# A change to a kernel

A Trainium2 kernel in Tile for eight cores. Each change is traced through the code before it is run; then its result is given, and at the end why.

## The inputs

From the reference program:

~~~python
D_MODEL = 1024
BATCH = 1
SEQ = 512
DEPTH = 1
CHUNK = 64
MIX_WIDTH = D_MODEL
HEAD_DIM = 64
ATTN_WIDTH = MIX_WIDTH // 2
RWKV_WIDTH = MIX_WIDTH - ATTN_WIDTH
ATTN_Q_HEADS = ATTN_WIDTH // HEAD_DIM
ATTN_KV_HEADS = 2
ATTN_GROUP = ATTN_Q_HEADS // ATTN_KV_HEADS
WINDOW = 128
WINDOW_CHUNKS = WINDOW // CHUNK
ROPE_THETA = 10000.0
RWKV_HEADS = RWKV_WIDTH // HEAD_DIM
RWKV_N = HEAD_DIM
D_DECAY_LORA = 32
D_AAA_LORA = 32
D_GATE_LORA = 96
D_FF = 2816
NORM_EPS = 1e-5
RWKV_GN_EPS = 64e-5
MASK_VALUE = -1e30
Q_COLS = ATTN_Q_HEADS * HEAD_DIM
KV_COLS = ATTN_KV_HEADS * HEAD_DIM
ATTN_COLS = Q_COLS + 2 * KV_COLS
RWKV_R_END = RWKV_WIDTH
RWKV_K_END = 2 * RWKV_WIDTH
RWKV_V_END = 3 * RWKV_WIDTH
RWKV_W_END = RWKV_V_END + D_DECAY_LORA
RWKV_A_END = RWKV_W_END + D_AAA_LORA
RWKV_COLS = RWKV_A_END + D_GATE_LORA
IN_COLS = ATTN_COLS + RWKV_COLS
kernel_name = "hymba_swa_sink_rwkv7_macaron"
~~~

The reference program's inputs, by name, type and shape, before any split over the cores:

~~~text
x: bfloat16 [1, 512, 1024]
ffn1_norm: bfloat16 [1024]
ffn1_w_gate: bfloat16 [1024, 2816]
ffn1_w_up: bfloat16 [1024, 2816]
ffn1_w_down: bfloat16 [2816, 1024]
mix_norm: bfloat16 [1024]
w_in: bfloat16 [1024, 2464]
attn_sinks: bfloat16 [8]
rwkv_shift_mu: bfloat16 [1696]
rwkv_w0: bfloat16 [512]
rwkv_w2: bfloat16 [32, 512]
rwkv_a0: bfloat16 [512]
rwkv_a2: bfloat16 [32, 512]
rwkv_g2: bfloat16 [96, 512]
rwkv_k_k: bfloat16 [512]
rwkv_k_a: bfloat16 [512]
rwkv_r_k: bfloat16 [8, 64]
rwkv_ln_w: bfloat16 [512]
rwkv_ln_b: bfloat16 [512]
w_out: bfloat16 [1024, 1024]
ffn2_norm: bfloat16 [1024]
ffn2_w_gate: bfloat16 [1024, 2816]
ffn2_w_up: bfloat16 [1024, 2816]
ffn2_w_down: bfloat16 [2816, 1024]
final_norm: bfloat16 [1024]
~~~

## The kernel

This version passes the check below. Parts that the changes do not touch are left out, as marked.

~~~python
import math
from contextlib import ExitStack
import ml_dtypes
import numpy as np
import concourse.bass as bass
from concourse import mybir
BF = mybir.dt.bfloat16
F32 = mybir.dt.float32
I32 = mybir.dt.int32
ALU = mybir.AluOpType
ACTF = mybir.ActivationFunctionType
AX = ("core_a", "core_b", "hbm")
# ... lines 13 to 38 left out
def _consts():
    p = np.arange(128)
    ident = np.eye(128, dtype=np.float32)
    sel = (p[:, None] % 16 == np.arange(16)[None, :]).astype(np.float32)
    same = (p[:, None] // 64) == (p[None, :] // 64)
    strict = ((p[:, None] < p[None, :]) & same).astype(np.float32)
    incl = ((p[:, None] <= p[None, :]) & same).astype(np.float32)
    ones = np.ones((128, 128), np.float32)
    blk2 = (p[:, None] // 64 == np.arange(2)[None, :]).astype(np.float32)
    id64 = (p[:, None] % 64 == np.arange(64)[None, :]).astype(np.float32)
    cb = np.concatenate([sel, 0.25 * sel, strict, incl, ones, blk2, id64], axis=1)
    pos = np.arange(512, dtype=np.float32)
    inv = (np.float32(10000.0) ** (-np.arange(0, 64, 2, dtype=np.float32) / np.float32(64))).astype(np.float32)
    ang = (pos[:, None] * inv[None, :]).astype(np.float32)
    cos, sin = np.cos(ang), np.sin(ang)
    cos2 = np.concatenate([cos, cos], 1).T
# ... lines 55 to 64 stand in the diff
    V, S, T, P, SY = nc.vector, nc.scalar, nc.tensor, nc.gpsimd, nc.sync
    id_np, cb_np, cf_np = _consts()
# ... lines 67 to 69 left out
    hi = np.float32(np.float32(1e-5 * D).astype(ml_dtypes.bfloat16))
    ep_np = np.stack([np.full(32, hi), np.full(32, np.float32(1e-5 * D) - hi)]).astype(ml_dtypes.bfloat16)
# ... lines 72 to 74 left out
    ) as pp:
        def wt(shape, dt, name, tag=None):
            return wp.tile(shape, dt, name=name, tag=tag or name)
        def st(shape, dt, name, bufs=2):
            return ap.tile(shape, dt, name=name, tag=name, bufs=bufs)
        def pmm(shape=(128, 512), dt=F32):
            return pp.tile(list(shape), dt, name="pmm", tag="mm", bufs=2)
        def ptt(shape, dt=F32):
            return pp.tile(list(shape), dt, name="ptt", tag="t", bufs=1)
        def pss_(h, shape, dt=F32):
            return pp.tile(list(shape), dt, name="ps%d" % h, tag="s%d" % h, bufs=2)
        def pz(shape, dt=F32):
            return pp.tile(list(shape), dt, name="pz", tag="z", bufs=1)
        cb = wt([128, cb_np.shape[1]], BF, "cb")
        cf = wt([128, cf_np.shape[1]], F32, "cf")
# ... lines 90 to 93 left out
        prm = wt([48, 128], BF, "prm")
        pr1 = wt([8, 128], BF, "pr1")
        ident = wt([128, 128], BF, "ident")
        wrkv = wt([128, 8, 3, 64], BF, "wrkv")
        wlo = wt([128, 8, 160], BF, "wlo")
        wqkv = wt([128, 8, 384], BF, "wqkv")
        lor = wt([128, 2, 128], BF, "lor")
        g2 = wt([96, 64], BF, "g2")
        lnw, lnb = wt([128, 64], BF, "lnw"), wt([128, 64], BF, "lnb")
# ... lines 103 to 107 left out
        S.dma_start(out=ident[:], in_=id_d[:])
        SY.dma_start(out=xt[:, 0], in_=x3[0:128])
        SY.dma_start(out=xt[:, 1], in_=x3[128:256])
        S.dma_start(out=pr1[:], in_=ins["ffn1_norm"].rearrange("(a b) -> a b", b=128))
# ... lines 112 to 116 left out
        def load_down(dst, src):
            SY.dma_start(out=dst[:, 0:2], in_=src[0:256].rearrange("(o p) f -> p o f", p=128))
            SY.dma_start(out=dst[0:96, 2], in_=src[256:352])
        SY.dma_start(out=xt[:, 2], in_=x3[256:384])
        SY.dma_start(out=xt[:, 3], in_=x3[384:512])
        load_down(wd1, ins["ffn1_w_down"])
        SY.dma_start(out=cb[:], in_=cb_d[:])
        V.memset(prm[:], 0.0)
        mu = ins["rwkv_shift_mu"]
        mu3 = mu[0:1536].rearrange("(a c) -> a c", a=3)
        SY.dma_start(out=prm[32:35, 0:64], in_=mu3[:, bass.ds(pid * 64, 64)])
        xv = x3.rearrange("(i t) d -> i t d", i=4)
        SY.dma_start(out=xo[:], in_=xv[:, bass.ds(pid * 16, 16)])
        w_in = ins["w_in"].rearrange("(o p) f -> p o f", p=128)
        w_r = w_in[:, :, 768:2304].rearrange("p o (j c) -> p o j c", j=3)
        SY.dma_start(out=wlo[:], in_=w_in[:, :, 2304:2464])
        for j in range(3):
            SY.dma_start(out=wrkv[:, :, j], in_=w_r[:, :, j, bass.ds(pid * 64, 64)])
        SY.dma_start(out=wqkv[:, :, 0:64], in_=w_in[:, :, bass.ds(pid * 64, 64)])
# ... lines 136 to 148 stand in the diff
        SY.dma_start(out=g2[:], in_=ins["rwkv_g2"][:])
        SY.dma_start(out=snk[:], in_=ins["attn_sinks"][:].partition_broadcast(128))
        SY.dma_start(out=lnw[:], in_=ins["rwkv_ln_w"][:].partition_broadcast(128))
# ... lines 152 to 164 stand in the diff
        P.memset(mhalf[:], -0.5)
        epsd = wt([2, 32], BF, "epsd")
        P.dma_start(out=epsd[:], in_=ep_d[:])
        onesf = wt([128, 128], F32, "onesf")
        P.memset(onesf[:], 1.0)
# ... lines 170 to 179 left out
        ) as cc:
            sems = list(cc.sems)
            def exchange(out, src, **kw):
# ... lines 183 to 188 stand in the diff
            V.tensor_copy(g1[:], pp1[:])
            h0 = wt([128, 8, 512], BF, "h0")
# ... lines 191 to 194 left out
            def x_load(i):
                pt, pb = pss_(0, [128, 5, 128], BF), pss_(1, [128, 3, 128], BF)
                for k in range(8):
                    T.transpose(pt[:, k] if k < 5 else pb[:, k - 5], xt[:, i, 128 * k : 128 * k + 128], ident[:])
                tk = slice(128 * i, 128 * i + 128)
                V.tensor_tensor(
                    out=h0[:, 0:5, tk],
                    in0=pt[:, 0:5],
                    in1=g1[:, 0:5].unsqueeze(2).broadcast_to([128, 5, 128]),
# ... lines 204 to 234 left out
            def params():
                V.tensor_copy(prm[32:41, 64:128], prm[32:41, 0:64])
                pps = ptt([128, 48], BF)
                T.transpose(pps[:], prm[:], ident[0:48, 0:48])
                V.tensor_copy(par[:], pps[:])
                V.tensor_scalar(out=par[:, 0:24], in0=pps[:, 0:24], scalar1=12.0, scalar2=None, op0=ALU.mult)
                V.tensor_scalar(out=par2[:, 0:2], in0=par[:, 36:38], scalar1=0.5, scalar2=None, op0=ALU.mult)
                V.tensor_scalar(out=par2[:, 2:3], in0=par[:, 39:40], scalar1=0.5, scalar2=None, op0=ALU.mult)
                V.tensor_scalar(
                    out=par2[:, 3:4], in0=par[:, 39:40], scalar1=-1.0, scalar2=1.0, op0=ALU.mult, op1=ALU.add
                )
                V.tensor_scalar(out=par2[:, 4:5], in0=par[:, 38:39], scalar1=-0.5, scalar2=None, op0=ALU.mult)
                V.tensor_scalar(
                    out=par2[:, 5:10], in0=par[:, 32:37], scalar1=-1.0, scalar2=1.0, op0=ALU.mult, op1=ALU.add
                )
                V.tensor_scalar(
                    out=par2[:, 10:11], in0=par[:, 41:42], scalar1=-1.0, scalar2=1.0, op0=ALU.mult, op1=ALU.add
                )
# ... lines 253 to 264 left out
            kk_p, rk_p = par[:, 38:39], par[:, 40:41]
            w0h, a0h, kah, kac, kkn = (par2[:, n : n + 1] for n in range(5))
# ... lines 267 to 269 left out
            def x_own():
                pxo = ptt([128, 8, 64], BF)
                for k in range(8):
                    T.transpose(pxo[:, k], xo[:, 128 * k : 128 * k + 128], ident[0:64, 0:64])
                S.copy(
# ... lines 275 to 277 left out
            def partial(i, lhs, rhs, rc, scale=None, ph=1):
                part = st([128, D], BF, "part", bufs=3)
                for n in range(2):
                    ps = pss_(ph, [128, 512])
                    for j, (l, r) in enumerate(zip(lhs, rhs)):
                        T.matmul(ps[:], lhsT=l, rhs=r[:, 512 * n : 512 * n + 512], start=j == 0, stop=j == len(lhs) - 1)
# ... lines 284 to 290 stand in the diff
                        V.tensor_copy(dst, ps[:])
                        yield
                    else:
                        V.tensor_scalar(out=dst, in0=ps[:], scalar1=scale, scalar2=None, op0=ALU.mult)
# ... lines 295 to 297 left out
            def ffn(h, rhs, wg, wu, wd, rc, norm=None, wait=None):
                H = st([128, 3, 256], BF, "H")
                pss, heads = [], {}
                split = (0, 4, 8) if norm is not None and h == 0 else (0, 8)
                def gate_up(m, k0, k1):
                    o, n = MT[m]
                    for gu, w in enumerate((wg, wu)):
                        for k in range(k0, k1):
                            first = k == 0 and gu == 0
                            with ExitStack() as es:
                                if not first:
                                    es.enter_context(tc.issue_after(heads[m].ins))
                                mm = T.matmul(
# ... lines 311 to 315 left out
                                    skip_group_check=True,
# ... lines 317 to 343 left out
                if len(split) == 3:
                    pss.extend((pmm([128, 2, 256]), pmm([128, 2, 256]), pz([128, 2, 256])))
                    for a, b in zip(split[:-1], split[1:]):
                        for m in range(3):
# ... lines 348 to 361 left out
                                yield
# ... lines 363 to 370 stand in the diff
                    for m in range(3):
                        pss.append(pmm([128, 2, 256]) if m < 2 else pz([128, 2, 256]))
# ... lines 373 to 378 left out
                        if m == 0 and wait is not None:
# ... lines 380 to 400 left out
            def reduce_norm(h, rc, sel, n, gain, hdst, out_dt_name):
# ... lines 402 to 432 left out
                V.scalar_tensor_tensor(out=a[:], in0=a[:], scalar=-10.0 / 3.0, in1=a[:], op0=ALU.add, op1=ALU.mult)
                yield
                V.scalar_tensor_tensor(out=r[:], in0=a[:], scalar=5.0, in1=r[:], op0=ALU.add, op1=ALU.mult)
                yield
                hs = st([128, 8, 2, 16], BF, "hs")
                V.tensor_tensor(
                    out=hs[:].rearrange("p k i q -> p k (i q)"),
                    in0=xg[:],
                    in1=r[:].unsqueeze(1).broadcast_to([128, 8, 32]),
# ... lines 442 to 444 left out
                if hdst is not None:
# ... lines 446 to 448 left out
                return hs
# ... lines 450 to 455 stand in the diff
            vm = wt([128, 5, 64], BF, "vm")
# ... lines 457 to 470 stand in the diff
            def proj(h, dst, w):
                for k in range(8):
                    for i in range(2):
                        T.matmul(dst[64 * i : 64 * i + 64], lhsT=w[:, k], rhs=ha[h][:, :, k, i, :], start=k == 0, stop=k == 7)
            def mix(h):
                pra, prb = pmm([128, 2, 128]), pmm([128, 2, 128])
# ... lines 477 to 480 left out
                def pj(j):
                    proj(h, prs[j], wrkv[:, :, j] if j < 3 else wlo[:, :, 0:64])
                def shift(js, outs_):
                    for j in js:
                        S.activation(out=mu_a[:, j, 1:129], in_=prs[j], func=ACTF.Copy, scale=mus[j])
# ... lines 486 to 508 left out
                yield from shift((3, 1), (("wa_", BF), ("k_", F32)))
# ... lines 510 to 513 left out
                yield from shift((0, 2), (("r_", F32), ("v_", BF)))
                r_, v_ = xsh[0], xsh[2]
                yield 1.4
                z = pss_(h, [128, 2, 128])
# ... lines 518 to 522 left out
                thw, tha = st([128, 128], F32, "thw"), st([128, 128], F32, "tha")
                S.activation(out=thw[:], in_=z[:, 0], func=ACTF.Tanh, scale=0.5, bias=w0h)
# ... lines 525 to 548 stand in the diff
                ei = st([128, 128], F32, "ei")
                S.activation(
                    out=ei[:].rearrange("p (c t) -> p c t", c=2), in_=cu[:, :, 1:65], func=ACTF.Exp, scale=CDEC
                )
                yield
# ... lines 554 to 562 stand in the diff
                yield
# ... lines 564 to 674 stand in the diff
                    stop=False,
                    skip_group_check=True,
# ... lines 677 to 687 stand in the diff
                            T.matmul(pl[:, 1], lhsT=lp[i][0], rhs=lp[i][1], start=True, stop=True)
                            if lv < 4:
                                T.matmul(pl[:, 0], lhsT=lp[i][1], rhs=lp[i][0], start=True, stop=True)
                            yield
                            nl = st([128, 2, 128], BF, "lp%d" % i)
                            lo = 0 if lv < 4 else 1
# ... lines 694 to 721 stand in the diff
                    for i in range(2):
                        T.matmul(
                            pm1[64 * i : 64 * i + 64, c], lhsT=zf[:, i, 0], rhs=bt[h][:, i, c], start=True, stop=True
# ... lines 725 to 727 left out
                for c in range(2):
                    V.scalar_tensor_tensor(
# ... lines 730 to 745 stand in the diff
                    i, c = n // 2, n % 2
                    ib = slice(64 * i, 64 * i + 64)
                    ob = slice(64, 128) if n in (1, 2) else slice(0, 64)
                    states.append(s_in)
                    if h == 1 and n == 3:
                        break
                    pst = pss_(h, [128, 64])
                    T.matmul(pst[ob], lhsT=bt[h][:, i, c], rhs=zf[:, i, 1], start=True, stop=False)
                    T.matmul(pst[ob], lhsT=kt[h][:, i, c], rhs=vt[:, i], start=False, stop=s_in is None)
                    if s_in is not None:
                        T.matmul(pst[ob], lhsT=m1[ib, c], rhs=s_in[ib], start=False, stop=True)
# ... lines 757 to 759 left out
                    St[0] = s_out
# ... lines 761 to 787 stand in the diff
                                skip_group_check=True,
# ... lines 789 to 792 left out
                    V.bn_stats(bs[:], py[:])
# ... lines 794 to 797 left out
                V.tensor_scalar(out=rs[:], in0=mv[:, :, 1], scalar1=64e-5, scalar2=None, op0=ALU.add)
                yield
                P.tensor_tensor(out=rs[:], in0=rs[:], in1=mhalf[:], op=ALU.pow)
                yield
                for i in range(2):
                    V.scalar_tensor_tensor(
                        out=yn[:, i], in0=pys[i][:], scalar=mv[:, i, 0:1], in1=gates[h][1][:, i], op0=ALU.subtract, op1=ALU.mult
                    )
                    yield
                for i in range(2):
                    V.scalar_tensor_tensor(
# ... lines 809 to 820 stand in the diff
                    T.matmul(
# ... lines 822 to 830 left out
                S.activation(out=mu_g[:, 1:257], in_=pg[0:96], func=ACTF.Copy, scale=mugd)
# ... lines 832 to 847 left out
                for i in range(2):
                    T.matmul(pgg[:, i], lhsT=sg[:, 128 * i : 128 * i + 128], rhs=g2h[:], start=True, stop=False)
                    T.matmul(pgg[:, i], lhsT=ones[0:96], rhs=g2h[:], start=False, stop=True)
                yield
                gg = st([128, 2, 64], F32, "gg")
                gates[h] = [gg, None]
                S.copy(gg[:], pgg[:])
                yield
                lg = st([128, 2, 64], F32, "lg")
                gates[h][1] = lg
                P.tensor_tensor(out=lg[:], in0=gg[:], in1=lnw[:].unsqueeze(1).broadcast_to([128, 2, 64]), op=ALU.mult)
                yield
            def attn(h):
                pq = pmm([128, 2, 2, 128])
                for a in range(2):
                    for s in range(2):
                        o = 128 * a + 64 * s
# ... lines 865 to 891 stand in the diff
                for a in range(2):
                    for i in range(2):
                        for s in range(2):
                            T.matmul(
                                pqk[0:64, a, i],
                                lhsT=ident[:, 64 * i : 64 * i + 64],
# ... lines 898 to 902 left out
                S.copy(
# ... lines 904 to 907 left out
                psc = ptt([128, 2, 128])
# ... lines 909 to 935 left out
                mx, nm = st([128, 2], F32, "mx"), st([128, 2], F32, "nm")
# ... lines 937 to 941 left out
                for i in range(2):
                    S.activation(
# ... lines 944 to 946 left out
                        scale=0.125,
# ... lines 948 to 985 left out
            def final(h):
                hs = yield from reduce_norm(h, rc2, sel4, 2, gl, None, "y")
                pfs = [pss_(h, [32, 512], BF) for _ in range(2)]
                for k in range(8):
                    T.transpose(
                        pfs[k // 4][:, 128 * (k % 4) : 128 * (k % 4) + 128],
                        hs[:, k].rearrange("p i q -> p (i q)"),
                        ident[:],
# ... lines 994 to 997 left out
                S.copy(ys[:, 0:512], pfs[0][:])
# ... lines 999 to 1003 left out
                SY.dma_start(
# ... lines 1005 to 1008 left out
                return lambda k: h0[:, k, 256 * h : 256 * h + 256]
# ... lines 1010 to 1015 stand in the diff
                yield
                yield 0.1
            def load2():
# ... lines 1019 to 1021 left out
                SY.dma_start(out=wg2[:], in_=ins["ffn2_w_gate"].rearrange("(o p) f -> p o f", p=128))
                load_down(wd2, ins["ffn2_w_down"])
                SY.dma_start(out=wu2[:], in_=ins["ffn2_w_up"].rearrange("(o p) f -> p o f", p=128))
                yield 0.1
            def run(jobs):
                end, clock, live, hold = {}, {}, {}, {}
                todo = dict(jobs)
                while todo or live:
                    for name in list(todo):
                        deps, make = todo[name]
                        if all(d in end for d, _ in deps):
# ... lines 1033 to 1035 left out
                    name = min((n for n in live if hold.get(n) is None or hold[n] in end), key=lambda n: clock[n])
                    if hold.get(name) is not None:
                        clock[name] = max(clock[name], end[hold.pop(name)])
                        continue
# ... lines 1040 to 1046 stand in the diff
                            end[name + dt] = clock[name]
# ... lines 1048 to 1059 stand in the diff
            x_sq(1)
            jobs = {
# ... lines 1062 to 1064 left out
                "n0": ((("f10", 1.2), ("setup", 0.0)), lambda: reduce_norm(0, rc1, sel4, 0, gm, ha[0], "a")),
                "load2": ((("n1", 2.0),), load2),
# ... lines 1067 to 1076 stand in the diff
                "b1": ((("o1", 2.0),), lambda: reduce_norm(1, rco, sel1, 1, gf, hb[1], "b")),
                "f20": ((("b0", 1.0),), lambda: ffn(0, r2(0), wg2, wu2, wd2, rc2)),
# ... lines 1079 to 1081 left out
            }
            wd2 = wt([128, 3, D], BF, "wd2", "xt")
# ... lines 1084 to 1087 stand in the diff
~~~

## The check

Each version is built for the chip and then run in the instruction-level simulator with its race detector on. The run must end, and the outputs must be finite and agree with the reference within bounds. A version can fail by a data race, a semaphore race, a deadlock, NaN or inf, wrong values, a read of memory that it has not written, or a refusal by the build. The simulator fills memory that was never written with NaN and refuses most reads of bytes that still belong to an earlier tile. Tile gives a tile its slot at its first write; tiles of one tag take their slots in the order in which the code first writes them, while other ready work may be reordered; a deadlock over slots is found when the kernel is built.

## Change 1, to the kernel above

~~~diff
--- before.py
+++ after.py
@@ -55,10 +55,7 @@
     sin2 = np.concatenate([-sin, sin], 1).T
     cs = np.stack([cos2, sin2], 1).reshape(64, 2, 2, 2, 128).transpose(2, 3, 0, 1, 4)
     cs = cs.transpose(1, 2, 0, 3, 4).reshape(128, 512)
-    smask = np.ones((128, 130), np.float32)
-    smask[:, 0] = 0.0
-    smask[:, 65] = 0.0
-    cf = np.concatenate([cs, smask], axis=1).astype(np.float32)
+    cf = cs.astype(np.float32)
     return ident.astype(ml_dtypes.bfloat16), cb.astype(ml_dtypes.bfloat16), cf
 def kernel(tc, ins, outs):
     nc = tc.nc
@@ -136,13 +133,6 @@
         SY.dma_start(out=wqkv[:, :, 128:192], in_=w_in[:, :, bass.ds(kvo + 512, 64)])
         SY.dma_start(out=wqkv[:, :, 256:320], in_=w_in[:, :, bass.ds(kvo + 640, 64)])
         SY.dma_start(out=cf[:], in_=cf_d[:])
-        for n, nm in enumerate(("mix_norm", "ffn2_norm", "final_norm")):
-            P.dma_start(out=prm[8 * n : 8 * n + 8], in_=ins[nm].rearrange("(a b) -> a b", b=128))
-        P.dma_start(out=prm[35:36, 0:64], in_=mu[1536:1600].unsqueeze(0))
-        for n, nm in enumerate(("rwkv_w0", "rwkv_a0", "rwkv_k_k", "rwkv_k_a")):
-            P.dma_start(out=prm[36 + n : 37 + n, 0:64], in_=ins[nm][:].unsqueeze(0))
-        P.dma_start(out=prm[40:41, 0:64], in_=ins["rwkv_r_k"][:])
-        P.dma_start(out=prm[41:42, 0:96], in_=mu[1600:1696].unsqueeze(0))
         V.memset(lor[:], 0.0)
         SY.dma_start(out=lor[0:32, 0, 0:64], in_=ins["rwkv_w2"][:])
         SY.dma_start(out=lor[32:64, 1, 0:64], in_=ins["rwkv_a2"][:])
@@ -152,13 +142,19 @@
         SY.dma_start(out=lnb[:], in_=ins["rwkv_ln_b"][:].partition_broadcast(128))
         SY.dma_start(out=wout[0:64], in_=ins["w_out"][bass.ds(pid * 64, 64)])
         SY.dma_start(out=wout[64:128], in_=ins["w_out"][bass.ds(pid * 64 + 512, 64)])
+        for n, nm in enumerate(("mix_norm", "ffn2_norm", "final_norm")):
+            SY.dma_start(out=prm[8 * n : 8 * n + 8], in_=ins[nm].rearrange("(a b) -> a b", b=128))
+        SY.dma_start(out=prm[35:36, 0:64], in_=mu[1536:1600].unsqueeze(0))
+        for n, nm in enumerate(("rwkv_w0", "rwkv_a0", "rwkv_k_k", "rwkv_k_a")):
+            SY.dma_start(out=prm[36 + n : 37 + n, 0:64], in_=ins[nm][:].unsqueeze(0))
+        SY.dma_start(out=prm[40:41, 0:64], in_=ins["rwkv_r_k"][:])
+        SY.dma_start(out=prm[41:42, 0:96], in_=mu[1600:1696].unsqueeze(0))
         sel1, sel4 = cb[:, 0:16], cb[:, 16:32]
         mask2 = cb[:, 32:288]
         ones = cb[:, 288:416]
         blk2 = cb[:, 416:418]
         id64 = cb[:, 418:482]
         cs = cf[:, 0:512].rearrange("p (h s t) -> p h s t", h=2, s=2)
-        smask = cf[:, 512:642]
         warm = wt([128, 512], BF, "warm")
         V.memset(warm[:], 0.0)
         mhalf = wt([128, 2], F32, "mhalf")
@@ -183,6 +179,9 @@
                 s = sems.pop(0)
                 inc = cc.remote_dma_broadcast_einops(out, src, remote_sem=s, **kw)
                 cc.wait_inc(s, inc, acquire=[out])
+            for i in range(8):
+                pw = pmm()
+                T.matmul(pw[:], lhsT=warm[:, 0:128], rhs=warm[:], start=True, stop=True)
             pp1 = ptt([128, 8], BF)
             T.transpose(pp1[:], pr1[:], ident[0:8, 0:8])
             g1 = wt([128, 8], F32, "g1")
@@ -284,7 +283,7 @@
                     yield
                     yield 0.65
                     dst = part[:, 512 * n : 512 * n + 512]
-                    if n == 0 or i % 2 == 0 or scale is not None:
+                    if n == 0 or (i % 2 == 0 and scale is None):
                         S.activation(out=dst, in_=ps[:], func=ACTF.Copy, scale=1.0 if scale is None else scale)
                         yield
                     elif scale is None:
@@ -363,8 +362,6 @@
                             yield from glu(m)
                     x_own()
                     yield
-                    params()
-                    yield
                     yield "gu"
                     yield 1.7
                 else:
@@ -450,6 +447,7 @@
             St = [None]
             gates = [None, None]
             prev_a = [None, None]
+            ctx = [{}, {}]
             prev_g = [None, None]
             qk = wt([64, 2, 512], BF, "qk")
             vi = wt([128, 4, 64], BF, "vi")
@@ -457,14 +455,14 @@
             zin = [wt([128, 2, 2, 64], BF, "zin%d" % h) for h in range(2)]
             bt = [wt([128, 2, 2, 64], BF, "bt%d" % h) for h in range(2)]
             kt = [wt([128, 2, 2, 64], BF, "kt%d" % h) for h in range(2)]
-            lws = [wt([128, 2, 65], F32, "lws%d" % h) for h in range(2)]
+            cus = [wt([128, 2, 65], F32, "cu%d" % h) for h in range(2)]
             mixed = [wt([128, 2, 128], BF, "mixed%d" % h) for h in range(2)]
             def mix_init():
                 for h in range(2):
                     P.memset(zin[h][:], 0.0)
                     P.memset(bt[h][:], 0.0)
                     P.memset(kt[h][:], 0.0)
-                    P.memset(lws[h][:], 0.0)
+                    P.memset(cus[h][:], 0.0)
                 P.memset(vm[64:128, 0], 0.0)
                 for a, b in ((64, 32), (96, 0), (192, 160), (224, 128)):
                     P.tensor_copy(wqkv[:, :, a : a + 32], wqkv[:, :, b : b + 32])
@@ -525,24 +523,17 @@
                 yield
                 S.activation(out=tha[:], in_=z[:, 1], func=ACTF.Tanh, scale=0.5, bias=a0h)
                 yield
-                V.tensor_scalar(
-                    out=lws[h][:, :, 1:65],
-                    in0=thw[:].rearrange("p (c t) -> p c t", c=2),
-                    scalar1=1.0,
-                    scalar2=None,
-                    op0=ALU.add,
-                )
-                yield
-                cu = st([128, 2, 65], F32, "cu")
-                V.tensor_tensor_scan(
-                    out=cu[:].rearrange("p c t -> p (c t)"),
-                    data0=smask,
-                    data1=lws[h][:].rearrange("p c t -> p (c t)"),
-                    initial=0.0,
-                    op0=ALU.mult,
-                    op1=ALU.add,
-                )
-                yield
+                cu = cus[h]
+                for c in range(2):
+                    V.tensor_tensor_scan(
+                        out=cu[:, c, 1:65],
+                        data0=onesf[:, 0:64],
+                        data1=thw[:, 64 * c : 64 * c + 64],
+                        initial=0.0,
+                        op0=ALU.add,
+                        op1=ALU.add,
+                    )
+                    yield
                 e_ = st([128, 2, 65], F32, "e_")
                 S.activation(out=e_[:], in_=cu[:], func=ACTF.Exp, scale=-CDEC)
                 yield
@@ -554,9 +545,10 @@
                 pc = e_[:, :, 64:65]
                 def ch(t):
                     return t.rearrange("p (c t) -> p c t", c=2)
-                ar = st([128, 2, 128], BF, "ar")
-                bk = st([128, 2, 128], BF, "bk")
-                bkd = st([128, 2, 128], BF, "bkd")
+                X = ctx[h]
+                X.update(r_=r_, v_=v_, pc=pc)
+                ar = X["ar"] = st([128, 2, 128], BF, "ar")
+                bk = X["bk"] = st([128, 2, 128], BF, "bk")
                 sqk = st([128, 128], BF, "sqk")
                 kc = st([128, 128], F32, "kc")
                 S.activation(out=sqk[:], in_=k_[:], func=ACTF.Square, scale=kk_p)
@@ -564,111 +556,70 @@
                 S.activation(out=kc[:], in_=k_[:], func=ACTF.Copy, scale=kac)
                 yield
                 q1, k2 = st([128, 128], F32, "q1"), st([128, 128], F32, "k2")
+                X["k2"] = k2
                 V.scalar_tensor_tensor(out=q1[:], in0=tha[:], scalar=1.0, in1=k_[:], op0=ALU.add, op1=ALU.mult)
                 yield
-                V.scalar_tensor_tensor(out=k2[:], in0=q1[:], scalar=kah, in1=kc[:], op0=ALU.mult, op1=ALU.add)
+                pss = pss_(h, [128, 2])
+                T.matmul(pss[:], lhsT=sqk[:], rhs=blk2, start=True, stop=True)
+                yield
+                inv = X["inv"] = st([128, 2], F32, "inv")
+                V.tensor_scalar(out=inv[:], in0=pss[:], scalar1=1e-24, scalar2=None, op0=ALU.max)
+                yield
+                V.reciprocal(inv[:], inv[:])
                 yield
                 V.scalar_tensor_tensor(
                     out=ch(ar[:, 0]), in0=ch(k_[:]), scalar=kk_p, in1=e_[:, :, 0:64], op0=ALU.mult, op1=ALU.mult
                 )
                 yield
+                V.scalar_tensor_tensor(out=bk[:, 0], in0=q1[:], scalar=kkn, in1=ei[:], op0=ALU.mult, op1=ALU.mult)
+                yield
+                V.scalar_tensor_tensor(out=k2[:], in0=q1[:], scalar=kah, in1=kc[:], op0=ALU.mult, op1=ALU.add)
+                yield
+                V.tensor_tensor(out=bk[:, 1], in0=k2[:], in1=ei[:], op=ALU.mult)
+                yield
                 V.tensor_tensor(out=ch(ar[:, 1]), in0=ch(r_[:]), in1=e_[:, :, 1:65], op=ALU.mult)
                 yield
-                V.scalar_tensor_tensor(out=bk[:, 0], in0=q1[:], scalar=kkn, in1=ei[:], op0=ALU.mult, op1=ALU.mult)
-                yield
-                V.tensor_tensor(out=bk[:, 1], in0=k2[:], in1=ei[:], op=ALU.mult)
-                yield
-                rk = st([128, 128], BF, "rk")
-                V.scalar_tensor_tensor(out=rk[:], in0=r_[:], scalar=rk_p, in1=k2[:], op0=ALU.mult, op1=ALU.mult)
-                yield
-                V.tensor_tensor(
-                    out=bkd[:].rearrange("p j (c t) -> p j c t", c=2),
-                    in0=bk[:].rearrange("p j (c t) -> p j c t", c=2),
-                    in1=pc.unsqueeze(1).broadcast_to([128, 2, 2, 64]),
-                    op=ALU.mult,
-                )
-                yield
                 yield 3.5
-                pss = pss_(h, [128, 4])
-                T.matmul(pss[:, 0:2], lhsT=sqk[:], rhs=blk2, start=True, stop=True)
-                T.matmul(pss[:, 2:4], lhsT=rk[:], rhs=blk2, start=True, stop=True)
-                yield
-                inv, bon = st([128, 2], F32, "inv"), st([128, 2], F32, "bon")
-                V.tensor_scalar(out=inv[:], in0=pss[:, 0:2], scalar1=1e-24, scalar2=None, op0=ALU.max)
-                yield
-                V.reciprocal(inv[:], inv[:])
-                yield
-                V.tensor_copy(bon[:], pss[:, 2:4])
-                yield
-                yield 0.6
-                gbs = []
-                gk = st([128, 2, 2, 128], BF, "gk")
+                pgm = pss_(h, [128, 2, 128])
                 for i in range(2):
                     b = slice(64 * i, 64 * i + 64)
-                    pgm = pss_(h, [128, 256])
-                    T.matmul(pgm[:], lhsT=bk[b, 0], rhs=ar[b].rearrange("p a t -> p (a t)"), start=True, stop=True)
-                    yield
-                    gb_ = st([128, 2, 128], BF, "gb%d" % i)
+                    T.matmul(pgm[:, i], lhsT=bk[b, 0], rhs=ar[b, 0], start=True, stop=True)
+                yield
+                gb = st([128, 2, 128], BF, "gb")
+                for i in range(2):
                     V.scalar_tensor_tensor(
-                        out=gb_[:].rearrange("p a t -> p (a t)"),
-                        in0=pgm[:],
+                        out=gb[:, i],
+                        in0=pgm[:, i],
                         scalar=inv[:, i : i + 1],
-                        in1=mask2,
+                        in1=mask2[:, 0:128],
                         op0=ALU.mult,
                         op1=ALU.mult,
                     )
                     yield
-                    gbs.append(gb_)
-                yield 1.0
-                for i in range(2):
-                    pgk = pss_(h, [128, 256])
-                    b = slice(64 * i, 64 * i + 64)
-                    T.matmul(pgk[:], lhsT=bk[b, 1], rhs=ar[b].rearrange("p a t -> p (a t)"), start=True, stop=True)
-                    yield
-                    gkr = st([128, 256], BF, "gkr")
-                    S.copy(gkr[:], pgk[:])
-                    yield
-                    V.tensor_tensor(
-                        out=gk[:, i].rearrange("p a t -> p (a t)"), in0=gkr[:], in1=mask2, op=ALU.mult
-                    )
-                    yield
-                yield 0.9
-                ptk, ptb = pss_(h, [128, 3, 128], BF), pss_(h, [128, 128], BF)
-                for j, src in enumerate((ar[:, 0], v_[:], bkd[:, 1])):
+                ptk = pss_(h, [128, 2, 128], BF)
+                for j, src in enumerate((ar[:, 0], v_[:])):
                     T.transpose(ptk[:, j], src, ident[:])
                 yield
-                T.transpose(ptb[:], bkd[:, 0], ident[:])
-                yield
-                vt = st([128, 2, 64], BF, "vt")
+                vt = X["vt"] = st([128, 2, 64], BF, "vt")
+                S.copy(vt[:], ptk[:, 1].rearrange("p (i c) -> p i c", i=2))
+                yield
                 S.copy(zin[h][:, :, 0], ptk[:, 0].rearrange("p (i c) -> p i c", i=2))
                 yield
-                S.copy(vt[:], ptk[:, 1].rearrange("p (i c) -> p i c", i=2))
-                yield
-                for c in range(2):
-                    cs_ = slice(64 * c, 64 * c + 64)
-                    V.tensor_tensor(
-                        out=bt[h][cs_, :, c],
-                        in0=ptb[cs_].rearrange("p (i c) -> p i c", i=2),
-                        in1=inv[cs_].unsqueeze(2).broadcast_to([64, 2, 64]),
-                        op=ALU.mult,
-                    )
-                    yield
-                    S.copy(kt[h][cs_, :, c], ptk[cs_, 2].rearrange("p (i c) -> p i c", i=2))
-                    yield
+                gk = st([128, 2, 128], BF, "gk")
+                yield from gk_part(h, 0, gk)
                 yield 0.8
                 yield "n"
                 plt = pss_(h, [128, 2, 128], BF)
                 for i in range(2):
-                    T.transpose(plt[:, i], gbs[i][:, 0], ident[:])
+                    T.transpose(plt[:, i], gb[:, i], ident[:])
                 yield
                 lt = st([128, 2, 128], BF, "lt")
                 S.copy(lt[:], plt[:])
                 yield
-                lp = [(lt[:, i], gbs[i][:, 0]) for i in range(2)]
-                zpd = pz([128, 4, 128])
-                zp = zpd[:, 0:2]
+                lp = [(lt[:, i], gb[:, i]) for i in range(2)]
+                zp = pz([128, 2, 128])
                 T.matmul(
-                    zp.rearrange("p i c -> p (i c)"),
+                    zp[:].rearrange("p i c -> p (i c)"),
                     lhsT=ident[:],
                     rhs=zin[h][:].rearrange("p i a c -> p (i a c)"),
                     start=True,
@@ -677,11 +628,14 @@
                 )
                 for i in range(2):
                     T.matmul(
-                        zp[:, i, 64:128], lhsT=gk[:, i, 0], rhs=vt[:, i], start=False, stop=False, skip_group_check=True
+                        zp[:, i, 64:128], lhsT=gk[:, i], rhs=vt[:, i], start=False, stop=False, skip_group_check=True
                     )
                 yield
                 for lv in range(6):
                     nlp = []
+                    zb = st([128, 2, 128], BF, "zb")
+                    V.tensor_copy(zb[:], zp[:])
+                    yield
                     if lv < 5:
                         for i in range(2):
                             pl = pss_(h, [128, 2, 128])
@@ -694,28 +648,20 @@
                             S.copy(nl[:, lo:2], pl[:, lo:2])
                             yield
                             nlp.append((nl[:, 0], nl[:, 1]))
-                    zb = st([128, 2, 128], BF, "zb")
-                    V.tensor_copy(zb[:], zp)
-                    yield
                     for i in range(2):
                         T.matmul(
                             zp[:, i], lhsT=lp[i][1], rhs=zb[:, i], start=False, stop=lv == 5, skip_group_check=True
                         )
                     yield
                     lp = nlp
-                    T.matmul(
-                        zpd[:, 2:4].rearrange("p a c -> p (a c)"),
-                        lhsT=warm[:, 0:128],
-                        rhs=warm[:, 0:256],
-                        start=False,
-                        stop=False,
-                        skip_group_check=True,
-                    )
-                    yield
                     yield 0.9
-                zf = st([128, 2, 2, 64], BF, "zf")
-                V.tensor_copy(zf[:].rearrange("p i a c -> p i (a c)"), zp)
-                yield
+                yield ("w%d" % h,)
+                yield ("u%d" % h,)
+                X["zf"] = None
+                zf = X["zf"] = st([128, 2, 2, 64], BF, "zf")
+                V.tensor_copy(zf[:].rearrange("p i a c -> p i (a c)"), zp[:])
+                yield
+                yield "zf"
                 yield 0.6
                 pm1 = pss_(h, [128, 2, 64])
                 for c in range(2):
@@ -730,16 +676,6 @@
                         out=m1[:, c], in0=id64, scalar=pc[:, c], in1=pm1[:, c], op0=ALU.mult, op1=ALU.add
                     )
                     yield
-                pq = pss_(h, [128, 128])
-                for i in range(2):
-                    ib = slice(64 * i, 64 * i + 64)
-                    T.matmul(pq[ib], lhsT=zf[:, i, 0], rhs=gbs[i][:, 1], start=True, stop=False)
-                    T.matmul(pq[ib], lhsT=ident[:, ib], rhs=ar[:, 1], start=False, stop=True)
-                    yield
-                qt = st([128, 128], BF, "qt")
-                S.copy(qt[:], pq[:])
-                yield
-                yield 0.6
                 states = []
                 s_in = St[0]
                 for n in range(4):
@@ -761,27 +697,21 @@
                     yield
                     s_in = s_out
                     yield 0.6
-                t2 = st([128, 2, 64], F32, "t2")
-                P.tensor_tensor(out=t2[:], in0=vt[:], in1=bon[:].unsqueeze(2).broadcast_to([128, 2, 64]), op=ALU.mult)
-                yield
-                P.tensor_tensor(out=t2[:], in0=t2[:], in1=lnb[:].unsqueeze(1).broadcast_to([128, 2, 64]), op=ALU.add)
-                yield
-                P.tensor_tensor(out=t2[:], in0=t2[:], in1=gates[h][0][:], op=ALU.mult)
-                yield
+                yield ("q%d" % h,)
                 mv, yn = st([128, 2, 2], F32, "mv"), st([128, 2, 64], F32, "yn")
                 pys = []
                 for i in range(2):
                     ib = slice(64 * i, 64 * i + 64)
                     py = pss_(h, [128, 64])
                     pys.append(py)
-                    T.matmul(py[:], lhsT=gbs[i][:, 1], rhs=zf[:, i, 1], start=True, stop=False, skip_group_check=True)
-                    T.matmul(py[:], lhsT=gk[:, i, 1], rhs=vt[:, i], start=False, stop=False, skip_group_check=True)
+                    T.matmul(py[:], lhsT=X["gbq"][:, i], rhs=zf[:, i, 1], start=True, stop=False, skip_group_check=True)
+                    T.matmul(py[:], lhsT=X["gkq"][:, i], rhs=vt[:, i], start=False, stop=False, skip_group_check=True)
                     for c in range(2):
                         s_c = states[2 * i + c]
                         if s_c is not None:
                             T.matmul(
                                 py[64 * c : 64 * c + 64],
-                                lhsT=qt[ib, 64 * c : 64 * c + 64],
+                                lhsT=X["qt"][ib, 64 * c : 64 * c + 64],
                                 rhs=s_c[ib],
                                 start=False,
                                 stop=True,
@@ -809,12 +739,127 @@
                         out=mixed[h][:, i, 64:128],
                         in0=yn[:, i],
                         scalar=rs[:, i : i + 1],
-                        in1=t2[:, i],
+                        in1=X["t2"][:, i],
                         op0=ALU.mult,
                         op1=ALU.add,
                     )
                     yield
                 yield 3.5
+            def gk_part(h, a, gk):
+                X = ctx[h]
+                pgk = pss_(h, [128, 2, 128])
+                for i in range(2):
+                    b = slice(64 * i, 64 * i + 64)
+                    T.matmul(pgk[:, i], lhsT=X["bk"][b, 1], rhs=X["ar"][b, a], start=True, stop=True)
+                yield
+                gkr = st([128, 2, 128], BF, "gkr")
+                S.copy(gkr[:], pgk[:])
+                yield
+                V.tensor_tensor(
+                    out=gk[:],
+                    in0=gkr[:],
+                    in1=mask2[:, 128 * a : 128 * a + 128].unsqueeze(1).broadcast_to([128, 2, 128]),
+                    op=ALU.mult,
+                )
+                yield
+            def mix_w(h):
+                X = ctx[h]
+                bkd = st([128, 2, 128], BF, "bkd")
+                V.tensor_tensor(
+                    out=bkd[:].rearrange("p j (c t) -> p j c t", c=2),
+                    in0=X["bk"][:].rearrange("p j (c t) -> p j c t", c=2),
+                    in1=X["pc"].unsqueeze(1).broadcast_to([128, 2, 2, 64]),
+                    op=ALU.mult,
+                )
+                yield
+                yield 0.5
+                ptb = pss_(h, [128, 128], BF)
+                T.transpose(ptb[:], bkd[:, 0], ident[:])
+                yield
+                for c in range(2):
+                    cs_ = slice(64 * c, 64 * c + 64)
+                    V.tensor_tensor(
+                        out=bt[h][cs_, :, c],
+                        in0=ptb[cs_].rearrange("p (i c) -> p i c", i=2),
+                        in1=X["inv"][cs_].unsqueeze(2).broadcast_to([64, 2, 64]),
+                        op=ALU.mult,
+                    )
+                    yield
+                ptc = pss_(h, [128, 128], BF)
+                T.transpose(ptc[:], bkd[:, 1], ident[:])
+                yield
+                for c in range(2):
+                    cs_ = slice(64 * c, 64 * c + 64)
+                    S.copy(kt[h][cs_, :, c], ptc[cs_].rearrange("p (i c) -> p i c", i=2))
+                    yield
+            def mix_u(h):
+                X = ctx[h]
+                gbq = X["gbq"] = st([128, 2, 128], BF, "gbq")
+                pgm = pss_(h, [128, 2, 128])
+                for i in range(2):
+                    b = slice(64 * i, 64 * i + 64)
+                    T.matmul(pgm[:, i], lhsT=X["bk"][b, 0], rhs=X["ar"][b, 1], start=True, stop=True)
+                yield
+                for i in range(2):
+                    V.scalar_tensor_tensor(
+                        out=gbq[:, i],
+                        in0=pgm[:, i],
+                        scalar=X["inv"][:, i : i + 1],
+                        in1=mask2[:, 128:256],
+                        op0=ALU.mult,
+                        op1=ALU.mult,
+                    )
+                    yield
+                gkq = X["gkq"] = st([128, 2, 128], BF, "gkq")
+                yield from gk_part(h, 1, gkq)
+                yield 0.5
+                rk = st([128, 128], BF, "rk")
+                V.scalar_tensor_tensor(out=rk[:], in0=X["r_"][:], scalar=rk_p, in1=X["k2"][:], op0=ALU.mult, op1=ALU.mult)
+                yield
+                psb = pss_(h, [128, 2])
+                T.matmul(psb[:], lhsT=rk[:], rhs=blk2, start=True, stop=True)
+                yield
+                bon = st([128, 2], F32, "bon")
+                V.tensor_copy(bon[:], psb[:])
+                yield
+                yield ("g%d" % h,)
+                t2 = X["t2"] = st([128, 2, 64], F32, "t2")
+                P.tensor_tensor(
+                    out=t2[:], in0=X["vt"][:], in1=bon[:].unsqueeze(2).broadcast_to([128, 2, 64]), op=ALU.mult
+                )
+                yield
+                P.tensor_tensor(out=t2[:], in0=t2[:], in1=lnb[:].unsqueeze(1).broadcast_to([128, 2, 64]), op=ALU.add)
+                yield
+                P.tensor_tensor(out=t2[:], in0=t2[:], in1=gates[h][0][:], op=ALU.mult)
+                yield
+            def mix_q(h):
+                X = ctx[h]
+                qt = X["qt"] = st([128, 128], BF, "qt")
+                pq = pss_(h, [128, 128])
+                for i in range(2):
+                    ib = slice(64 * i, 64 * i + 64)
+                    T.matmul(pq[ib], lhsT=X["zf"][:, i, 0], rhs=X["gbq"][:, i], start=True, stop=False)
+                    T.matmul(pq[ib], lhsT=ident[:, ib], rhs=X["ar"][:, 1], start=False, stop=True)
+                yield
+                S.copy(qt[:], pq[:])
+                yield
+            def attn_v(h):
+                pv = ptt([128, 128])
+                proj(h, pv[:], wqkv[:, :, 256:320])
+                yield
+                yield 1.0
+                vT = st([128, 128], BF, "vT")
+                S.copy(vT[:], pv[:])
+                yield
+                pvt = ptt([128, 2, 64], BF)
+                T.transpose(pvt[:].rearrange("p i c -> p (i c)"), vT[:], ident[:])
+                yield
+                S.copy(vi[:, 2 * h : 2 * h + 2], pvt[:])
+                yield
+                S.copy(vm[0:64, 2 * h : 2 * h + 2], pvt[0:64])
+                yield
+                S.copy(vm[64:128, 2 * h + 1 : 2 * h + 3], pvt[64:128])
+                yield
             def gate(h):
                 pg = pmm([128, 256])
                 for k in range(8):
@@ -865,27 +910,10 @@
                         proj(h, pq[:, a, s], wqkv[:, :, o : o + 64])
                         yield
                         yield 1.0
-                pv = ptt([128, 128])
-                proj(h, pv[:], wqkv[:, :, 256:320])
-                yield
-                yield 1.0
-                vT = st([128, 128], BF, "vT")
-                S.copy(vT[:], pv[:])
-                yield
                 ro = st([128, 2, 2, 128], BF, "ro")
                 V.tensor_tensor(
                     out=ro[:], in0=pq[:], in1=cs[:, h].unsqueeze(1).broadcast_to([128, 2, 2, 128]), op=ALU.mult
                 )
-                yield
-                yield 1.6
-                pvt = ptt([128, 2, 64], BF)
-                T.transpose(pvt[:].rearrange("p i c -> p (i c)"), vT[:], ident[:])
-                yield
-                S.copy(vi[:, 2 * h : 2 * h + 2], pvt[:])
-                yield
-                S.copy(vm[0:64, 2 * h : 2 * h + 2], pvt[0:64])
-                yield
-                S.copy(vm[64:128, 2 * h + 1 : 2 * h + 3], pvt[64:128])
                 yield
                 yield 1.6
                 pqk = ptt([128, 2, 2, 128])
@@ -1010,6 +1038,8 @@
             def r2(h):
                 return lambda k: hb[h][:, :, k].rearrange("p R i q -> p i R q")
             def setup():
+                params()
+                yield
                 params2()
                 yield
                 mix_init()
@@ -1040,7 +1070,7 @@
                     try:
                         id0 = nc.get_next_instruction_name()
                         dt = next(live[name])
-                        print("ATOM", name, id0, nc.get_next_instruction_name(), repr(dt))
+                        LOG.append("ATOM %s %s %s %r" % (name, id0, nc.get_next_instruction_name(), dt))
                         if isinstance(dt, tuple):
                             hold[name] = dt[0]
                         elif isinstance(dt, str):
@@ -1048,12 +1078,9 @@
                         else:
                             clock[name] += dt or 0.0
                     except StopIteration:
-                        print("ATOM", name, id0, nc.get_next_instruction_name(), "END")
+                        LOG.append("ATOM %s %s %s END" % (name, id0, nc.get_next_instruction_name()))
                         end[name] = clock[name]
                         del live[name]
-            for i in range(6):
-                pw = pmm()
-                T.matmul(pw[:], lhsT=warm[:, 0:128], rhs=warm[:], start=True, stop=True)
             x_load(0)
             x_load(1)
             x_sq(0)
@@ -1067,10 +1094,18 @@
                 "m0": ((("n0", 0.8), ("f11", 0.0)), lambda: mix(0)),
                 "g0": ((("m0z", 0.0),), lambda: gate(0)),
                 "g1": ((("m1z", 0.0), ("g0", 0.0)), lambda: gate(1)),
-                "t0": ((("m0n", 0.5),), lambda: attn(0)),
+                "t0": ((("v0", 0.0),), lambda: attn(0)),
+                "v0": ((("m0n", 0.5),), lambda: attn_v(0)),
+                "v1": ((("m1n", 0.5), ("t0", 0.0)), lambda: attn_v(1)),
+                "w0": ((("m0n", 0.5),), lambda: mix_w(0)),
+                "w1": ((("m1n", 0.5),), lambda: mix_w(1)),
+                "u0": ((("m0n", 0.5),), lambda: mix_u(0)),
+                "u1": ((("m1n", 0.5),), lambda: mix_u(1)),
+                "q0": ((("m0zf", 0.5),), lambda: mix_q(0)),
+                "q1": ((("m1zf", 0.5),), lambda: mix_q(1)),
                 "n1": ((("f11", 1.0), ("m0z", 0.0)), lambda: reduce_norm(1, rc1, sel4, 0, gm, ha[1], "a")),
                 "m1": ((("n1", 2.5), ("m0n", 0.5)), lambda: mix(1)),
-                "t1": ((("m1n", 0.5), ("t0", 0.0)), lambda: attn(1)),
+                "t1": ((("v1", 0.0), ("t0", 0.0)), lambda: attn(1)),
                 "o0": ((("m0", 0.0), ("t0", 0.0)), lambda: w_out(0)),
                 "b0": ((("o0", 2.0),), lambda: reduce_norm(0, rco, sel1, 1, gf, hb[0], "b")),
                 "o1": ((("m1", 0.0), ("t1", 0.0)), lambda: w_out(1)),
@@ -1084,4 +1119,7 @@
             wg2 = wt([128, 8, FF], BF, "wg2")
             wu2 = wt([128, 8, FF], BF, "wu2")
             with tc.manual_schedule(engines={mybir.EngineType.PE}):
+                LOG = []
                 run(jobs)
+                for _ in range(2):
+                    print(chr(10) + chr(10).join(LOG), flush=True)
~~~

### Trace

1. The hunks in order.
- `_consts`: `smask` goes; `cf` shrinks from 642 to 512 columns.
- Parameter loads into `prm` move from the Pool queue to SP, after the `wout` loads.
- Eight warm-up matmuls into `pmm` (tag "mm") come before `pp1`; the six later ones go.
- `partial`: the split between ScalarE and VectorE for `dst` changes.
- `params()` moves from `ffn` to `setup`.
- `ctx`, `cus` replace `lws`; two scans replace one.
- `mix`: `gb`, `gk` halves, PSUM tiles of tag "s0"/"s1" reshaped; `zp` is a 2x128 tile of tag "z".
- New jobs `mix_w`, `mix_u`, `mix_q`, `attn_v`, with holds in `run`; `print` becomes `LOG`.

2. `cf`. The remaining user is `cs = cf[:, 0:512]`, exactly the new width. The only printed reader of `smask` was the removed scan. Closed.

3. `prm`. `V.memset(prm[:], 0.0)` precedes all row loads in code, and rows 0-23, 32-34, 35, 36-39, 40, 41 are disjoint. `params()` copies `prm[32:41]`, then transposes; Tile orders that behind the DMAs. `setup` runs `params()` before `params2()`, and "n0" names ("setup", 0.0), so `gm` is written before `reduce_norm(0, ...)`. The deps of "setup" itself are left out. Nothing printed reads `par` earlier.

4. Warm-up. `warm` is written by `V.memset(warm[:], 0.0)` ahead of the loop. Eight `pw` tiles rotate over the two "mm" banks, with no reader and therefore no wait on another engine. Closed.

5. `partial`. With `scale` set and n = 1, the code now reaches `V.tensor_scalar(out=dst, in0=ps[:], scalar1=scale, ...)`, formerly unreachable. One PSUM input and an SBUF bf16 output are legal for VectorE. Both halves of `part` are still written, with the same factor. Closed.

6. Scan. Does the new recurrence equal the old? Old: mask times state, plus (thw + 1), restarted at columns 0 and 65. New: state = (1 + state) + thw, `initial=0.0`, separately for c = 0 and c = 1. First trip t = 0 gives 1 + thw[0]; t = 63 gives the whole chunk sum. Column 0 of `cus[h]` is zeroed by `P.memset(cus[h][:], 0.0)` in `mix_init`, ahead of "m0" through setup and "n0". `onesf[:, 0:64]` is written by `P.memset(onesf[:], 1.0)`. The values match.

7. Holds. Can `run` lock up? m0 yields "n", which frees w0 and u0 after 0.5; m0 then holds on w0 and u0. u0 holds on "g0", which needs "m0z" only. Then m0 yields "zf", which frees q0, and holds on q0. q0 reads `X["gbq"]`, `X["zf"]`, `X["ar"]`, all set by then. v0 precedes t0, and v1 waits for m1n and t0. No cycle in these names; for h = 1 the order is the same, with g1 behind g0.

8. Tag "z", one slot. Might m1 write its `zp` on the PE before m0's last level, so the PE waits on work queued behind it? m0's sixth level starts 5 x 0.9 = 4.5 after "m0n". m1 starts at 0.5 or more after "m0n" and passes 1.4, 3.5 and 0.8 before its `zp`, at least 6.2 after. The six levels lie ahead on the PE. The release needs only the VectorE copy to `zf`, which depends on `zp`, not on w0 or u0. Closed.

9. `zp` accumulation. The identity matmul has `start=True` and covers 256 columns; the `gk` and level matmuls have start False onto set bits. At lv = 0, lv = 3 and lv = 5, `zb` copies `zp` before that level's update, with the same `lp`. Moving the copy above the squarings leaves the arithmetic unchanged.

10. `pgm` in `mix`. The new lines are `pgm = pss_(h, [128, 2, 128])`, then for i = 0, 1 with `b = slice(64 * i, 64 * i + 64)`: `T.matmul(pgm[:, i], lhsT=bk[b, 0], rhs=ar[b, 0], start=True, stop=True)`. The tile holds 2 x 128 x 4 = 1024 bytes per partition, so it lies in one 2 KiB bank.
For i = 0 the operands start at partition 0 with K = 64: array rows 0-63. For i = 1 they start at partition 64: rows 64-127. Each output is 128 partitions, so all four quadrants are written by both, columns 0-127 and 128-255.

11. Does anything order the two? Both are on TensorE, adjacent, in one atom with no yield between, and no reader separates them. Queue order is all they get. The Trainium skill, on PSUM, states that different row tiles cannot access one PSUM bank at the same time and that software must synchronize them; two such writes of one tiling mode, at four or more fp32 columns each, into one bank and quadrant raise the collision error even in different columns. The TensorE page adds that matmuls in distinct row groups run concurrently, starting about 4 ns apart.
Disjoint columns therefore do not save them.

12. Did the removed form share this? There, `pgm = pss_(h, [128, 256])` was taken inside the i loop, so each row tile had its own PSUM tile, and two live tiles never share a bank. The new form merges them. The suspicion stands.

13. Repeats. `gk_part` writes `pgk[:, i]` from `X["bk"][b, 1]` and `X["ar"][b, a]`, the same pattern, for a = 0 in `mix` and a = 1 in `mix_u`. `mix_u` does it again with its own `pgm`. By contrast `py` keeps one tile per i, and `pq[ib]` in `mix_q` uses K = 128 with column tiles, which may share a bank.

14. `has_written` in `pgm`: the second `start=True` clears the bank's bits, but neither column half accumulates later, so no value is lost that way. The fault is the overlap alone.

15. Remaining new reads. `X["inv"]`, `X["k2"]`, `X["vt"]`, `X["pc"]` are written in `mix` before "n". `t2` reads `gates[h][0]` after the hold on gate. Long-lived `st` tiles (`ar`, `bk`, `inv`, `vt`, `zf`) have two slots for h = 0 and 1. `kt` is written from `ptc` and `bt` from `ptb` in `mix_w`, ended before `zf`. In `mix_w`, `bkd[:, 1]` is read at its own transpose. These close. SBUF shrinks on balance: `smask`, the `cu` tiles and the larger `gk` go.

16. Weighing. Schedule, slots, arithmetic and reads close on printed lines. The merged `pgm`, reached first in mix(0), puts two row tiles into one bank back to back without order, on every schedule, and `pgk` repeats it. The forecast is a PSUM bank conflict, reported as a race, before any output is compared.

Verdict before the run: it fails with a data race (chance of passing: 24 in 100).

### Result

The version failed with a data race.

~~~text
concourse.bass_interp.WorkerRaceCondition: Worker process crashed during simulation: 3 (exit code 1), 5 (exit code 1), 6 (exit code 1), 8 (exit code 1)
Worker 3 raised bass_rust.PsumBankConflict: PSUM bank conflict (core 2): PE WRITE(ps0_1152) and the earlier PE WRITE(ps0_1152) both use PSUM bank 4, partitions 0-31, and nothing orders them: the earlier instruction is PE instruction #602 and engine PE is only synchronized with PE instructions through #582. PSUM collision: two Tensor Engine matmuls from different row tiles (stationary operands at SBUF partitions 0 and 64, tiling mode 64x128) write the same PSUM bank quadrant (partitions 0-127 and 0-127) without ordering. The PE array runs different row tiles of one tiling mode concurrently; on  [cut]
Prior Instruction I-1153 :  PE Matmult out=[dt.float32@ps0_1152_set:[[256, 128], [1, 128]]] in=[dt.bfloat16@ar_993_set:[[256, 64], [1, 128]], dt.bfloat16@bk_994_set:[[256, 64], [1, 128]]] start_tensor_calc=True stop_tensor_calc=True tile_size=(64, 128) tile_position=(0, 0) ldweights=False  layer=timed_kernel
Current Instruction I-1154 :  PE Matmult out=[dt.float32@ps0_1152_set+128:[[256, 128], [1, 128]]] in=[dt.bfloat16@ar_993_set+16384:[[256, 64], [1, 128]], dt.bfloat16@bk_994_set+16384:[[256, 64], [1, 128]]] start_tensor_calc=True stop_tensor_calc=True tile_size=(64, 128) tile_position=(64, 0) ldweights=False  update:S[PE_88]+=2 layer=timed_kernel
Prior Instruction Traceback:
File "kernel.py", line 1123, in kernel
run(jobs)
File "kernel.py", line 1072, in run
dt = next(live[name])
File "kernel.py", line 586, in mix
T.matmul(pgm[:, i], lhsT=bk[b, 0], rhs=ar[b, 0], start=True, stop=True)
~~~

## Trying a fix

Steps 10 to 13 found this fault. I-1153 and I-1154 are the two `pgm` matmuls of `mix`, at tile positions (0, 0) and (64, 0), both in `ps0_1152`, bank 4. `pgk` and the `pgm` of `mix_u` repeat it. The repair gives each row tile its own PSUM tile.

~~~diff
--- before.py
+++ after.py
@@ -581,14 +581,13 @@
                 yield
                 yield 3.5
-                pgm = pss_(h, [128, 2, 128])
+                gb = st([128, 2, 128], BF, "gb")
                 for i in range(2):
                     b = slice(64 * i, 64 * i + 64)
-                    T.matmul(pgm[:, i], lhsT=bk[b, 0], rhs=ar[b, 0], start=True, stop=True)
-                yield
-                gb = st([128, 2, 128], BF, "gb")
-                for i in range(2):
+                    pgm = pss_(h, [128, 128])
+                    T.matmul(pgm[:], lhsT=bk[b, 0], rhs=ar[b, 0], start=True, stop=True)
+                    yield
                     V.scalar_tensor_tensor(
                         out=gb[:, i],
-                        in0=pgm[:, i],
+                        in0=pgm[:],
                         scalar=inv[:, i : i + 1],
                         in1=mask2[:, 0:128],
@@ -748,12 +747,12 @@
             def gk_part(h, a, gk):
                 X = ctx[h]
-                pgk = pss_(h, [128, 2, 128])
+                gkr = st([128, 2, 128], BF, "gkr")
                 for i in range(2):
                     b = slice(64 * i, 64 * i + 64)
-                    T.matmul(pgk[:, i], lhsT=X["bk"][b, 1], rhs=X["ar"][b, a], start=True, stop=True)
-                yield
-                gkr = st([128, 2, 128], BF, "gkr")
-                S.copy(gkr[:], pgk[:])
-                yield
+                    pgk = pss_(h, [128, 128])
+                    T.matmul(pgk[:], lhsT=X["bk"][b, 1], rhs=X["ar"][b, a], start=True, stop=True)
+                    yield
+                    S.copy(gkr[:, i], pgk[:])
+                    yield
                 V.tensor_tensor(
                     out=gk[:],
@@ -796,13 +795,12 @@
                 X = ctx[h]
                 gbq = X["gbq"] = st([128, 2, 128], BF, "gbq")
-                pgm = pss_(h, [128, 2, 128])
                 for i in range(2):
                     b = slice(64 * i, 64 * i + 64)
-                    T.matmul(pgm[:, i], lhsT=X["bk"][b, 0], rhs=X["ar"][b, 1], start=True, stop=True)
-                yield
-                for i in range(2):
+                    pgm = pss_(h, [128, 128])
+                    T.matmul(pgm[:], lhsT=X["bk"][b, 0], rhs=X["ar"][b, 1], start=True, stop=True)
+                    yield
                     V.scalar_tensor_tensor(
                         out=gbq[:, i],
-                        in0=pgm[:, i],
+                        in0=pgm[:],
                         scalar=X["inv"][:, i : i + 1],
                         in1=mask2[:, 128:256],
~~~

Each row tile now writes its own tile of tag "s0" or "s1"; two live tiles never share a bank, and a reused slot waits for its reader on VectorE or ScalarE. PSUM still counts eight banks. Each new tile is read without further PE work, so the extra rotations should not lock the two slots. The remaining risk is a second fault hidden behind the early stop, in the new jobs or in left-out lines such as those of `gate`. Chance of passing: 80 in 100.

The patched version passed the check.

The pass confirms that all three places together meet the check, and that the new tiles bring no slot deadlock; no hunk was tested alone, and the patched version was not run on a chip. The patch cures the fault: row tiles get separate banks and may still overlap. It gives up the merged PSUM tiles and the single `S.copy` in `gk_part`, which becomes two. The printed code shows no other place to mend.

## Why change 1 failed

The deciding rule is in the Trainium skill's PSUM page: different row tiles may not write one bank and quadrant at the same time, and software must order them. Before the change, a separate PSUM tile per `i` protected these lines. A chip would be harmed: the skill measured error 1004 for such writes at four or more fp32 columns per matmul, and here there are 128 (this kernel on a chip: not run).

The trace in hindsight. The forecast was right. Steps 10 and 11 decided it, and step 12 named what protected the earlier code.

Step 13 named the same fault in `gk_part` and in `mix_u`'s `pgm`; the patched version has neither. The run of the failing version stopped at `mix`, so neither was shown there.

The patched version keeps the scans, the holds, the `zp` accumulation and the moved `prm` loads, so the doubts closed in steps 3, 6, 7, 8 and 9 are settled for the check. Step 3 left the dependencies of "setup" open because those lines are left out. Step 8 rested on the clocks by which `run` picks the next job; the lines that start a job's clock are left out. Step 15 counted the smaller `gk` as saved SBUF, but `gkq` takes that space back; the saving is `smask` and the `cu` tiles.

To carry over. When matmuls with K below 128 are batched into one PSUM tile, compare the start partitions of their stationary operands: different row tiles of one tiling mode that write the same bank and quadrant need separate banks, a wait or an explicit drain, even with disjoint columns.
